# A change to a kernel

A Trainium2 kernel in raw Bass. Each change is traced through the code before it is run; then its result is given, and at the end why.

## The inputs

From the reference program:

~~~python
D_MODEL = 1024
BATCH = 1
SEQ = 1024
DEPTH = 2
DEC_BATCH = 8
DEC_SEQ = 4
PAST_LEN = 4096
PAGE_SIZE = 128
N_META = 16
N_AB = (DEPTH + 1) // 2
N_POOL = DEPTH // 2
H_A = 8
Q_LORA = 384
KV_LORA = 256
NOPE_DIM = 64
ROPE_DIM = 32
V_DIM = 64
ROPE_BASE = 10000.0
Q_BLOCK = 128
SM_SCALE = (NOPE_DIM + ROPE_DIM) ** -0.5
H_B = 8
N_B = 64
D_B = H_B * N_B
DECAY_LORA = 64
AAA_LORA = 64
GATE_LORA = 160
RWKV_IN = 3 * D_B + DECAY_LORA + AAA_LORA + GATE_LORA
MLA_IN = Q_LORA + KV_LORA + ROPE_DIM
N_IN = MLA_IN + RWKV_IN
D_MIX = H_A * V_DIM + D_B
GN_EPS = 64e-5
POOL_WINDOWS = (2, 4, 8, 16)
N_POOL_GROUPS = 4
POOL_GC = D_MODEL // N_POOL_GROUPS
W_MAX = 16
D_FF = 4 * D_MODEL
RMS_EPS = 1e-6
kernel_name = 'hybrid_mla_rwkv7_pool_step'
~~~

The reference program's inputs, by name, type and shape:

~~~text
x_prompt: float32 [1, 1024, 1024]
x_sample: float32 [8, 4, 1024]
cache_ckv: float32 [1, 320, 128, 256]
cache_kpe: float32 [1, 320, 128, 32]
page_table: int32 [8, 32]
state_wkv: float32 [1, 8, 8, 64, 64]
state_shift: float32 [1, 8, 1824]
state_pool: float32 [1, 8, 15, 1024]
meta_tokens: float32 [16, 1024]
g_mix_pre: float32 [2, 1024]
g_mix_post: float32 [2, 1024]
g_ffn_pre: float32 [2, 1024]
g_ffn_post: float32 [2, 1024]
w_in: float32 [1, 1024, 2496]
g_q: float32 [1, 384]
w_uq: float32 [1, 384, 768]
g_kv: float32 [1, 256]
w_uk: float32 [1, 256, 8, 64]
w_uv: float32 [1, 256, 8, 64]
mu_shift: float32 [1, 1824]
w0: float32 [1, 512]
w2: float32 [1, 64, 512]
a0: float32 [1, 512]
a2: float32 [1, 64, 512]
g2: float32 [1, 160, 512]
k_k: float32 [1, 512]
k_a: float32 [1, 512]
r_k: float32 [1, 8, 64]
ln_w: float32 [1, 512]
ln_b: float32 [1, 512]
w_out: float32 [1, 1024, 1024]
w_pool: float32 [1, 4, 256, 256]
pool_scale: float32 [1, 1024]
w_up: float32 [2, 1024, 4096]
w_down: float32 [2, 4096, 1024]
~~~

## The kernel

This version passes the check below. Parts that the changes do not touch are left out, as marked.

~~~python
from contextlib import ExitStack
import collections
import numpy as np
import concourse.bass as bass
from concourse import mybir
from concourse.alu_op_type import AluOpType as ALU
F32 = mybir.dt.float32
F32R = mybir.dt.float32r
ACT = mybir.ActivationFunctionType
AX = mybir.AxisListType
P = 128
D = 1024
KC = D // P
N_META, SEQ = 16, 1024
NP = N_META + SEQ
DB, DS = 8, 4
NS = DB * DS
PAD = 16
S0 = NP + PAD
TP = S0 + NS
TILES = [(0, 364), (364, 362), (726, 362)]
assert sum(n for _, n in TILES) == TP
# ... lines 23 to 25 left out
assert sum(n for _, n in CTILES) == TC
# ... lines 27 to 29 left out
def parts(n):
    at, c = CTILES[n]
# ... lines 32 to 34 left out
Q_LORA, KV_LORA, ROPE = 384, 256, 32
H, HD, PAIRS = 8, 64, 4
# ... lines 37 to 44 left out
Z_Q, Z_KV, Z_PE, Z_R, Z_K, Z_V, Z_WA, Z_G, NZ = 0, 3, 5, 6, 10, 14, 18, 19, 20
N_FB = 8
SLABS = N_FB * 8
# ... lines 48 to 55 left out
CH = 32
# ... lines 57 to 63 left out
NCONST, LATE = _at, CONSTS["ones"][0]
# ... lines 65 to 67 left out
        at, n = CONSTS[name]
# ... lines 69 to 98 left out
def rotary_tables():
    half = ROPE // 2
# ... lines 101 to 105 left out
class Counter:
    def __init__(self, nc, ctx, name):
        self.sem = ctx.enter_context(nc.semaphore(name))
        self.base = 0
    def at(self, n):
        return self.base + n
# ... lines 112 to 118 stand in the diff
def pair_weights(w):
    at = 3 * 2 * P
    return (w[:, 0:at].rearrange("p (k m) -> p k m", k=3), w[:, at:at + 2 * P].rearrange("p (k m) -> p k m", k=2),
            w[:, at + 2 * P:].rearrange("p (k m) -> p k m", k=2))
# ... lines 123 to 125 left out
    def link(self, instruction):
        self.n += 1
        instruction.then_inc(self.counter.sem, 1)
        self.engine.wait_ge(self.counter.sem, self.counter.at(self.start + self.n))
    def iteration(self, i, length):
        self.before, self.length = self.start + self.n, length
# ... lines 132 to 137 left out
def build(nc, io, stop_after=99):
    with ExitStack() as top:
        Program(nc, io, top).emit(stop_after)
class Program:
    def __init__(self, nc, io, top):
        self.nc, self.io, self.top = nc, io, top
        self.vec = self.sb(top, "vec", [P, NVEC])
        self.late = self.sb(top, "late_const", [P, NCONST - LATE])
        self.ps = top.enter_context(nc.psum_tensor("ps", [P, 8, 512], F32))
        self.counters, self.retired = {}, []
    def sb(self, ctx, name, shape, dt=F32, side="left"):
        return ctx.enter_context(self.nc.sbuf_tensor(name, shape, dt, side=side))
# ... lines 150 to 156 left out
        at = VECS[name][0] + k
        return self.vec[:, at:at + n]
    def c(self, name, rows=slice(0, P), lo=0, hi=None):
        at, n = CONSTS[name]
        of, at = (self.late, at - LATE) if at >= LATE else (self.const, at)
# ... lines 162 to 166 left out
    def project(self, z, h, last, shift, diff, w2a2):
        nc, ps, io = self.nc, self.ps, self.io
# ... lines 169 to 174 left out
        JOBS = [("pre", n) for n in range(3)] + [("q", n) for n in range(3)] + [("kv", n) for n in range(3)]
        CHUNKS = {"pre": KC, "q": 3, "kv": 2}
        FIRST = {"q": Z_Q, "kv": Z_KV}
# ... lines 178 to 180 left out
        with ExitStack() as ctx:
# ... lines 182 to 186 left out
            with nc.Block() as block:
                @block.sync
                def _(sp):
                    def slab(m):
                        if m >= 2:
                            sp.wait_ge(g["slab_tails"].sem, g["slab_tails"].at(m - 1))
                        sp.dma_start(raw[:, m % 2, :, :], io["w_in"][m:m + 1].rearrange("a p k m -> p (a k) m")).then_inc(landed[m % 2].sem, 16)
                    def x_tile(n):
                        at, c = CTILES[n]
                        sp.dma_start(x0[:, :, at:at + c], io["xc"][:, :, at:at + c]).then_inc(x_in[n].sem, 16)
                    sp.dma_start(self.vec[:, :], io["vec"]).then_inc(g["loaded"].sem, 16)
                    slab(0)
                    x_tile(0)
                    x_tile(1)
                    x_tile(2)
                    slab(1)
                    for to, of in ((self.late[:, :], io["const"][:, LATE:]), (shift[:, :, :], io["shift_in"]), (self.const[:, :], io["const"][:, 0:LATE]), (w2a2[:, :], io["w2a2"])):
                        sp.dma_start(to, of).then_inc(g["late_in"].sem, 16)
                    for m in range(2, NZ):
                        slab(m)
                @block.tensor
                def _(pe):
                    mm = nc.tensor.matmul
                    def sums(j):
# ... lines 211 to 245 left out
                def _(act):
# ... lines 247 to 298 left out
                def _(pool):
                    for m in range(NZ):
                        r = m % 2
                        pool.wait_ge(g["slab_heads"].sem, g["slab_heads"].at(m + 1))
                        nc.gpsimd.tensor_tensor(ring[r][:, 1, :, :], raw[:, r, :, :], ring[r][:, 0, :, :].bitcast(F32), ALU.subtract).then_inc(g["slab_tails"].sem, 1)
                @block.vector
                def _(dve):
# ... lines 306 to 317 left out
                    def keep(j):
# ... lines 319 to 325 left out
                        for k in range(CHUNKS[kind]):
                            for zc, tc, w in parts(n):
                                to = z[:, FIRST[kind] + k, zc:zc + w]
                                end = stt(out=to, in0=to, scalar=self.v("g_" + kind, k), in1=ps[:, 7, tc:tc + w], op0=ALU.mult, op1=ALU.mult)
                        end.then_inc(g["rstd_out"].sem, 1)
                    def evacuate(m, n):
                        at, c = CTILES[n]
                        dve.wait_ge(g["product"].sem, g["product"].at(tiles_before(m, n)))
                        for zc, tc, w in parts(n):
                            end = tt(z[:, m, zc:zc + w], ps[:, 3 * (m % 2) + n, tc:tc + w], rstd[:, at + tc:at + tc + w], ALU.mult)
                        end.then_inc(g["emptied"].sem, 1)
# ... lines 337 to 379 left out
    def rwkv(self, z, last, w2a2, pair_w, rope):
        nc, ps, io = self.nc, self.ps, self.io
        B_FULL = NP // P
        N_BLOCKS = B_FULL + 1
        LEVELS = 4
# ... lines 385 to 405 left out
        def rr(e):
            return slice(HD * e, HD * e + HD)
        with ExitStack() as ctx:
            def sb(name, shape):
                return self.sb(ctx, "rw_" + name, shape)
# ... lines 411 to 415 left out
            sw, a, kk, ksq, ke, cump, kp, bp, kpe, bpe = (work[:, n, :, :] for n in range(10))
# ... lines 417 to 421 left out
            MK, MB = sb("MK", [P, 2, PAIRS, 2, CH]), sb("MB", [P, 2, PAIRS, 2, CH])
            X, BT, PM = sb("X", [P, 2, 2, PAIRS, CH]), sb("BT", [P, LEVELS, 2, PAIRS, CH]), sb("PM", [P, 2, PAIRS, CH])
            TT, eye_end = sb("TT", [P, 4, PAIRS, HD]), sb("eye_end", [P, 4, PAIRS, HD])
            S = sb("S", [P, 4, PAIRS, HD])
# ... lines 426 to 450 left out
            with nc.Block() as block:
                @block.sync
                def _(sp):
                    for to, of in ((g2[:, :, :], "g2"), (lnw[:, :], "lnw"), (lnb[:, :], "lnb"), (S_s[:, :, :, :], "state")):
                        sp.dma_start(to, io[of]).then_inc(g["rw_loaded"].sem, 16)
                    sp.dma_start(io["shift"], last[:, :, :]).then_inc(g["rw_out"].sem, 16)
                    sp.dma_start(pair_w[:, :].unsqueeze(1), io["w_pair"][0:1].rearrange("a p m -> p a m")).then_inc(self.counter("pair_w").sem, 16)
                    sp.wait_ge(g["state"].sem, g["state"].at(4 * B_FULL + 1))
                    sp.dma_start(io["wkv_p"], S[:, (4 * B_FULL + 1) % 4, :, :]).then_inc(g["rw_out"].sem, 16)
                    sp.wait_ge(g["y_inside"].sem, g["y_inside"].at(N_BLOCKS))
                    sp.dma_start(rope[:, :, :], io["rope"]).then_inc(self.counter("rope_in").sem, 16)
                    sp.wait_ge(g["s_state"].sem, g["s_state"].at(PAIRS))
                    sp.dma_start(io["wkv_s"], S_s[:, :, :, :]).then_inc(g["rw_out"].sem, 16)
                    sp.wait_ge(g["rw_out"].sem, g["rw_out"].at(48))
# ... lines 465 to 489 left out
                            end = nc.tensor.transpose(pb(3, i)[:, p, :], o[0:w, 2 * p:2 * p + 2, :].rearrange("t e v -> t (e v)"), self.c("ident", slice(0, w), hi=w))
# ... lines 491 to 703 left out
                    pe.wait_ge(self.counter("pair_w").sem, self.counter("pair_w").at(16))
                    pe.wait_ge(g["s_state"].sem, g["s_state"].at(3))
                    for n in range(EARLY_JOBS):
                        self.pair_products(z, pair_w, JOBS[n], FIRST_BANKS[n]).then_inc(self.counter("proj").sem, 1)
# ... lines 708 to 784 left out
                            copy(PM[0:w, :, :, :].rearrange("t e p c -> t (e p c)"), ps[0:w, 4, 0:2 * P]).then_inc(g["p_out"].sem, 1)
# ... lines 786 to 843 left out
                def _(dve):
# ... lines 845 to 917 left out
                    def level_out(i, l):
# ... lines 919 to 921 left out
                        to = x if l < LEVELS else turned
# ... lines 923 to 1021 left out
                def _(pool):
# ... lines 1023 to 1070 left out
                    def bonus_of(i):
# ... lines 1072 to 1077 left out
                        tt(bonus_v[0:w, :, :], bonus_v[0:w, :, :], lnb[0:w, :].rearrange("p (h v) -> p h v", h=H), ALU.add).then_inc(g["bonus_v"].sem, 1)
# ... lines 1079 to 1099 left out
            for n in g:
                events = several.get(n, 1)
# ... lines 1102 to 1112 left out
    def pair_products(self, z, w, job, bank):
        mm, ps = self.nc.tensor.matmul, self.ps
        wq, wk, wv = pair_weights(w)
        what, e, half = job
        cols = slice(512 * half, 512 * half + 512)
        if what == "rest":
            C = REST.stop - REST.start
# ... lines 1120 to 1132 left out
        else:
            for j in range(4):
                at = N_META + P * (4 * half + j)
                for k in range(2):
                    end = mm(ps[:, bank, P * j:P * j + P], z[:, Z_KV + k, at:at + P], wv[:, k, :], start=(k == 0), stop=(k == 1))
        return end
# ... lines 1139 to 1175 stand in the diff
        def before(u):
            return max((v for v in range(u) if slots(u) & slots(v)), default=-1)
        STEP_OF = []
        for u in range(U):
            STEP_OF.append(max(u - AHEAD, before(u), STEP_OF[-1] if u else -1))
        def flips_v(u):
            return sum(kind(unit(v)[1]) == WIDE for v in range(u + 1))
        def ended(u):
            if not 0 <= u < U or unit(u)[2] == 0:
                return None
            p, b, _, _ = unit(u)
# ... lines 1187 to 1191 left out
        def queries(b):
            return slice(0, N_META) if b == 0 else slice(FIRST + P * (b - 1), FIRST + P * b)
        def rr(e):
            return slice(HD * e, HD * e + HD)
        def own_banks(b, e):
            if kind(b) == WIDE:
                return ps[:, 2 * e:2 * e + 2, :].rearrange("p a b -> p (a b)")
            return ps[:, 4 + e, :]
        def meta_place(b, e):
            if b == 8:
                return ps[:, 4 + e, 0:P]
            return own_banks(b, e)[:, P * b:P * b + P]
# ... lines 1204 to 1219 stand in the diff
                    sp.dma_start(io["ckv"], z[:, Z_KV:Z_KV + 2, :]).then_inc(g["latent_out"].sem, 16)
# ... lines 1221 to 1227 stand in the diff
                    sp.wait_ge(g["latent_out"].sem, g["latent_out"].at(32))
                @block.tensor
                def _(pe):
                    mm = nc.tensor.matmul
                    def project(p, n):
                        if n == 0:
# ... lines 1234 to 1241 stand in the diff
                        if before(u) >= 0:
                            pe.wait_ge(g["flip"].sem, g["flip"].at(before(u) + 1))
                            pe.wait_ge(g["flip_v"].sem, g["flip_v"].at(flips_v(before(u))))
                        if u == 0:
# ... lines 1246 to 1264 stand in the diff
                        pe.wait_ge(g["probs"].sem, g["probs"].at(u + 1))
                        of, ident = row(b, e, n), self.c("ident", slice(0, n), hi=n)
                        for j in range(b):
                            nc.tensor.transpose(own_banks(b, e)[:, P * j:P * j + n], of[:, P * j:P * j + P], ident)
                        nc.tensor.transpose(meta_place(b, e)[0:N_META, 0:n], of[:, P * b:P * b + N_META], ident).then_inc(g["flipped"].sem, 1)
                    def values(p, b, k):
                        n = P if b else N_META
                        pe.wait_ge(g["flip"].sem, g["flip"].at(end_of(p, b) + 1))
                        pe.wait_ge(g["flip_v"].sem, g["flip_v"].at(flips_v(end_of(p, b))))
                        if k:
                            pe.wait_ge(g["values_out"].sem, g["values_out"].at(k))
                        by = turned[kind(b)]
# ... lines 1277 to 1281 left out
                        end.then_inc(g["values"].sem, 1)
                    for n in range(EARLY_JOBS, NJ):
                        project(0, n)
                    for u in range(U):
                        if STEP_OF[u] < 0:
                            scores(u)
                    for s in range(U + 1):
                        if s < U:
                            turn(s)
                        if ended(s - 1):
                            values(*ended(s - 1))
# ... lines 1293 to 1300 stand in the diff
                    def evacuate(p, n):
                        what, e, half = JOBS[n]
# ... lines 1303 to 1331 stand in the diff
                        to = turned[kind(b)]
                        act.wait_ge(g["flipped"].sem, g["flipped"].at(u + 1))
                        k = last_block_of(kind(b), u)
                        if k is not None:
                            act.wait_ge(g["values"].sem, g["values"].at(k + 1))
                        m = min(b, 4)
                        if m:
                            end = copy(to[:, e, 0:m, :], own_banks(b, e)[:, 0:m * P].rearrange("p (a b) -> p a b", a=m))
                        if b < 4 or b == 8:
                            end = copy(to[0:N_META, e, b, 0:n], meta_place(b, e)[0:N_META, 0:n])
                        end.then_inc(g["flip"].sem, 1)
                    def exp(u):
# ... lines 1344 to 1350 left out
                        end = nc.scalar.activation(row(b, e, n)[:, 0:cols], own_banks(b, e)[0:n, 0:cols], ACT.Exp, bias=bias, scale=SM_SCALE,
                                                   accum_out=small(sums, b, e, n, 0, 1))
                        end.then_inc(g["exp_done"].sem, 1)
                    def out(p, b, k):
                        n = P if b else N_META
                        act.wait_ge(g["values"].sem, g["values"].at(k + 1))
                        copy(z[:, Z_K + p, queries(b)], out_place()[:, 0:n]).then_inc(g["values_out"].sem, 1)
                    copy(ident_r[:, :], self.c("ident"))
                    copy(causal_r[:, :], self.c("causal")).then_inc(g["masks"].sem, 1)
# ... lines 1360 to 1371 stand in the diff
                        if s < U:
                            flip(s)
                        if s + 2 < U:
# ... lines 1375 to 1384 stand in the diff
                def _(dve):
                    chain = Chain(dve, self.counter("dve_own"))
                    link = chain.link
# ... lines 1388 to 1403 stand in the diff
                            return
                        dve.wait_ge(g["flipped"].sem, g["flipped"].at(u + 1))
                        k = last_block_of(WIDE, u)
                        if k is not None:
                            dve.wait_ge(g["values"].sem, g["values"].at(k + 1))
                        if b > 4:
                            end = nc.vector.tensor_copy(turned[WIDE][:, e, 4:b, :], own_banks(b, e)[:, 4 * P:b * P].rearrange("p (a b) -> p a b", b=P))
                        if b < 8:
                            end = nc.vector.tensor_copy(turned[WIDE][0:N_META, e, b, 0:n], meta_place(b, e)[0:N_META, 0:n])
                        end.then_inc(g["flip_v"].sem, 1)
                    def neg_max(u):
                        p, b, e, n = unit(u)
                        dve.wait_ge(g["scores"].sem, g["scores"].at(u + 1))
# ... lines 1417 to 1423 left out
                        nc.vector.tensor_scalar(small(nm, b, e, n), top, -SM_SCALE, None, ALU.mult).then_inc(g["neg_max"].sem, 1)
                    def normalise(u):
                        p, b, e, n = unit(u)
                        dve.wait_ge(g["exp_done"].sem, g["exp_done"].at(u + 1))
                        total = small(sums, b, e, n, 0, 1)
                        if b == 8:
                            link(tt(total, total, small(sums, b, e, n, 1, 2), ALU.add))
                        link(nc.vector.reciprocal(small(rs, b, e, n), total))
                        of = row(b, e, n)[:, 0:P * b + N_META]
# ... lines 1433 to 1443 stand in the diff
                    for s in range(U):
                        if s + 1 < U:
                            normalise(s + 1)
# ... lines 1447 to 1456 stand in the diff
                g[n].passed(U)
    def sample_attention(self, z, qsn, qpe, kps, tables, later):
        nc, ps, io = self.nc, self.ps, self.io
# ... lines 1460 to 1463 left out
        QUARTERS, STEP = 4, 8
        STEPS = DB * QUARTERS
        SLOTS = 8
        LANES = range(0, STEP // 2), range(STEP // 2, STEP)
        pages_in = [[self.counter(f"pages_in{lane}_{r}") for r in range(SLOTS)] for lane in range(len(LANES))]
        ROW = KV_LORA + ROPE
        QR = H * DS
        KEYS = 2 * P
        with ExitStack() as ctx:
            def sb(name, shape, dt=F32):
                return self.sb(ctx, "sa_" + name, shape, dt)
            C = sb("C", [P, SLOTS, STEP, ROW])
# ... lines 1476 to 1480 left out
            mx, negm = sb("mx", [P, 2]), sb("negm", [P, 1])
# ... lines 1482 to 1497 left out
            number = {unit: n for n, unit in enumerate(units)}
# ... lines 1499 to 1512 left out
            def load(engine, t, lane):
                if t >= SLOTS:
                    engine.wait_ge(g["valued"].sem, g["valued"].at(t - SLOTS + 1))
                for at in range(LANES[lane].start, LANES[lane].stop, 4):
                    some = range(at, at + 4)
                    found = [engine.value_load(table[0:1, t * STEP + j:t * STEP + j + 1], min_val=0, max_val=POOL_PAGES - 1) for j in some]
                    for j, page in zip(some, found):
                        engine.dma_start(C[:, t % SLOTS, j:j + 1, :], io["pool"][bass.ds(page, 1)].rearrange("a p m -> p a m")).then_inc(pages_in[lane][t % SLOTS].sem, 16)
            with nc.Block() as block:
                @block.sync
                def _(sp):
                    sp.wait_ge(g["sa_in"].sem, g["sa_in"].at(64))
                    for t in range(STEPS):
                        load(sp, t, 0)
                    sp.wait_ge(g["valued"].sem, g["valued"].at(STEPS))
                    for n in range(2):
                        sp.dma_start(later.raws[n][:, :, :], io["w_out"][n:n + 1].rearrange("a p k m -> p (a k) m")).then_inc(self.counter(f"slab_in{n}").sem, 16)
                @block.gpsimd
                def _(pool):
                    pool.wait_ge(g["sa_in"].sem, g["sa_in"].at(64))
                    for t in range(STEPS):
                        load(pool, t, 1)
                @block.tensor
                def _(pe):
                    mm = nc.tensor.matmul
                    ident = self.c("ident")
# ... lines 1539 to 1557 left out
                            last = nc.tensor.transpose(ps[0:NS, bank, 0:QR], En[:, :], self.c("ident", slice(0, QR), hi=QR))
# ... lines 1559 to 1561 left out
                    def scores(t):
# ... lines 1563 to 1573 left out
                    def values(t, e):
# ... lines 1575 to 1620 left out
                    nc.tensor.transpose(ps[:, 1, 0:DB], dT[:, :], self.c("ident", slice(0, DB), hi=DB)).then_inc(g["w_turn"].sem, 1)
# ... lines 1622 to 1654 left out
                def place(copy, c, i, n, row):
                    to = qx[row:row + 32, c, n, :, :]
# ... lines 1657 to 1660 left out
                def _(act):
# ... lines 1662 to 1702 left out
                def _(dve):
# ... lines 1704 to 1738 left out
                    parts = dT[:, :].rearrange("b (c q) -> b c q", c=4)
# ... lines 1740 to 1773 left out
            def sb(name, shape, dt=F32, scope=ctx):
                return self.sb(scope, "ds_" + name, shape, dt)
# ... lines 1776 to 1818 left out
        at, c = CTILES[t]
        return z[:, (Z_K + k if k < PAIRS else Z_R + k - PAIRS), at:at + c]
    def z_tail(self, room, k, t):
        at, c = CTILES[t]
        return room.zl[:, k + PAIRS if k < PAIRS else k - PAIRS, at:at + c]
    def dense(self, z, room):
        nc, ps, io = self.nc, self.ps, self.io
# ... lines 1826 to 1833 left out
        PASSES = [(layer, group) for layer in range(2) for group in range(2)]
        UP, SL = 4, 8
        OUT_SLOTS = 3 * KC
        FIRST = {p: SLABS * n for n, p in enumerate(PASSES)}
# ... lines 1838 to 1853 left out
        number = {key: q for q, key in enumerate(products)}
# ... lines 1855 to 1871 left out
        events = [0]
# ... lines 1873 to 1883 left out
        h, sq, u, wp, rl, zl, zh, x, y, raws, split, rstd, r4, carry, sa, sbb, ext, wa, wb, full = room
        with ExitStack() as ctx:
# ... lines 1886 to 1892 left out
            with nc.Block() as block:
# ... lines 1894 to 2049 left out
                def _(act):
# ... lines 2051 to 2075 left out
                    def heads(layer, t, j, ks):
# ... lines 2077 to 2164 left out
                def _(pool):
                    add = nc.gpsimd.tensor_tensor
                    for n in range(OUT_SLOTS):
                        t, k = divmod(n, KC)
                        pool.wait_ge(g["slab_tails"].sem, g["slab_tails"].at(n + 1))
                        pool.dma_start(x[:, k, cols(t)], io["xc"][:, k, cols(t)]).then_inc(x_in[t].sem, 16)
                        if t < 2:
                            pool.wait_ge(g["z_head"].sem, g["z_head"].at(KC + n + 1))
                            add(z_tail(k, t + 1), z_rows(k, t + 1), zh[t + 1][:, k, :].bitcast(F32), ALU.subtract).then_inc(g["z_tail_pool"].sem, 1)
                    for j in range(6, 18):
                        c = wide(tile_of(j))
                        for part in range(4):
                            pool.wait_ge(g["squared"].sem, g["squared"].at(4 * j + part + 1))
                            if part:
                                pool.wait_ge(g["added"].sem, g["added"].at(added_at(j, part - 1)))
                                add(sq[1][:, 0, 0:c], sq[1][:, 0, 0:c], sq[1][:, 1, 0:c], ALU.add).then_inc(g["added"].sem, 1)
                                pool.wait_ge(g["added"].sem, g["added"].at(added_at(j, part) - 1))
                            with_part = sq[1][:, 0, 0:c] if part else sq[0][:, 1, 0:c]
                            add(sq[0][:, 0, 0:c], sq[0][:, 0, 0:c], with_part, ALU.add).then_inc(g["added"].sem, 1)
                    n = POST_NUMBER[LAST(2)]
                    for k in range(1, KC, 2):
                        pool.wait_ge(g["scaled"].sem, g["scaled"].at(KC * n + k + 1))
                        add(x[:, k, cols(2)], x[:, k, cols(2)], y[:, k, cols(2)], ALU.add).then_inc(g["x_late"].sem, 1)
                @block.vector
                def _(dve):
# ... lines 2190 to 2245 left out
                    def window_sums(t, grp):
# ... lines 2247 to 2250 left out
                        src, to, other = ext[t][:, ks, :], wa[t], wb[t]
                        ssrc, sto, sother = full[:, ks], sa[:, :, :, :], sbb[:, :, :, :]
                        for step in range(grp + 1):
# ... lines 2254 to 2260 left out
                            src, to, other = to, other, to
                            ssrc, sto, sother = sto, sother, sto
                        return src, ssrc
                    def pool(t, grp, src, ssrc):
# ... lines 2265 to 2274 left out
                        stt(out=y[:, ks, at + skip:at + own[t]], in0=src[:, :, KEPT + skip:], scalar=1.0 / w, in1=ext[t][:, ks, KEPT + skip:],
                            op0=ALU.mult, op1=ALU.subtract).then_inc(g["pooled"].sem, 1)
# ... lines 2277 to 2330 left out
                    for i in range(N_SLABS):
# ... lines 2332 to 2335 left out
                        for q, half, n, bank, before in uses[i]:
# ... lines 2337 to 2347 left out
                            else:
                                tt(y[:, m, cols(n)], y[:, m, cols(n)], ps[:, bank, 0:c], ALU.add).then_inc(g["emptied"].sem, 1)
                        if r < UP:
                            for n in GROUPS[group]:
                                e = up_number[i, n]
                                dve.wait_ge(g["u_head"].sem, g["u_head"].at(e + 1))
                                tt(u[:, 1, r, u_cols(n)], rl[:, e % 2, 0:wide(n)], u[:, 0, r, u_cols(n)].bitcast(F32), ALU.subtract).then_inc(g["u_tail"].sem, 1)
# ... lines 2355 to 2360 left out
    def emit(self, stop_after):
        HELD = PAIRS * NS + DB * H * DS + NS + DB * N_PAGES + PAIRS * KV_LORA + 2 * H * HD + DB * NS
        for lane in range(2):
            for r in range(8):
                self.counter(f"pages_in{lane}_{r}")
# ... lines 2366 to 2371 stand in the diff
            last = self.sb(mix, "last", [P, 15, 1 + DB])
            w2a2 = self.sb(mix, "w2a2", [P, D_B])
            with ExitStack() as inner:
                h = self.sb(inner, "h0", [P, 2, KC, TC], F32R, side="right")
                shift = self.sb(inner, "shift_rows", [P, 15, DB], side="right")
                diff = self.sb(inner, "diff", [P, 1, TP], side="right")
                self.project(z, h, last, shift, diff, w2a2)
            if stop_after == 1:
                return
            with ExitStack() as inner:
# ... lines 2382 to 2388 stand in the diff
                qsn = self.sb(inner, "qsn", [P, PAIRS, NS])
                qpe = self.sb(inner, "qpe", [ROPE, DB, H, DS])
                kps = self.sb(inner, "kps", [ROPE, NS])
# ... lines 2392 to 2394 left out
                self.prompt_attention(z, pair_w, qsn, qpe, kps, (table[:, :], wukT[:, :, :], wuv[:, :, :], mask[:, :, :]), room)
# ... lines 2396 to 2401 left out
def lay_out(i):
# ... lines 2403 to 2413 left out
    half = ROPE // 2
# ... lines 2415 to 2422 left out
    passes = []
# ... lines 2424 to 2431 left out
        at, n = VECS[name]
# ... lines 2433 to 2447 left out
    for name, of in (("lnw", "ln_w"), ("lnb", "ln_b")):
# ... lines 2449 to 2471 left out
def kernel(**inputs):
# ... lines 2473 to 2476 left out
    io = {k: nc.dram_tensor(k + "_dram", a.shape, mybir.dt.from_np(a.dtype), kind="ExternalInput").ap() for k, a in arrays.items()}
    for k, shape in OUTS.items():
        io[k] = nc.dram_tensor(k + "_dram", shape, F32, kind="ExternalOutput").ap()
# ... lines 2480 to 2498 left out
~~~

## The check

Each version is built for the chip and then run in the instruction-level simulator with its race detector on. The run must end, and the outputs must be finite and agree with the reference within bounds. A version can fail by a data race, a semaphore race, a deadlock, NaN or inf, wrong values, a read of memory that it has not written, or a refusal by the build. The simulator fills memory that was never written with NaN and refuses most reads of bytes that still belong to an earlier tile.

## Change 1, to the kernel above

~~~diff
--- before.py
+++ after.py
@@ -112,7 +112,7 @@
     def passed(self, n):
         self.base += n
 DenseRoom = collections.namedtuple("DenseRoom", "h sq u wp rl zl zh x y raws split rstd r4 carry sa sbb ext wa wb full")
-JOBS = [("q", e, half) for e in range(2) for half in range(2)] + [("rest", 0, 0), ("k", 0, 0), ("k", 0, 1), ("v", 0, 0), ("v", 0, 1)]
+JOBS = [("rest", 0, 0)] + [("q", e, half) for e in range(2) for half in range(2)] + [("k", 0, 0), ("k", 0, 1), ("v", 0, 0), ("v", 0, 1)]
 NJ, EARLY_JOBS = len(JOBS), 3
 FIRST_BANKS = (2, 4, 5, 6, 7, 0, 1, 3, 2)
 REST = slice(8 * P, TP)
@@ -1139,37 +1139,36 @@
     def attention_room(self, ctx):
         def sb(name, shape, dt=F32):
             return self.sb(ctx, "pa_" + name, shape, dt)
-        room = {"QT": sb("QT", [P, 2, 2, TP]), "KT": sb("KT", [96, 2, 2, TP]), "V": sb("V", [P, 2, 9, P]),
-                "ident": sb("ident", [P, P], F32R), "causal": sb("causal", [P, P], F32R), "mx": sb("mx", [P, 4, 2]), "sums": sb("sums", [P, 4, 2]),
-                "nm": sb("nm", [P, 4]), "rs": sb("rs", [P, 4])}
-        sb("between", [P, 120])
-        return room | {"rope": sb("rope", [P, 2, TP]), "rot": sb("rot", [P, TP]), "E_wide": sb("E_wide", [P, 2, 8 * P + N_META]),
-                       "E_narrow": sb("E_narrow", [P, 2, 3 * P + N_META]), "PT_wide": sb("PT_wide", [P, 2, 9, P]), "PT_narrow": sb("PT_narrow", [P, 2, 4, P])}
+        part = [P, 2, 2, NP]
+        room = {"QL": sb("QL", part, F32R), "KH": sb("KH", part, F32R), "E_wide": sb("E_wide", [P, 2, 8 * P + N_META]), "E_narrow": sb("E_narrow", [P, 2, 3 * P + N_META]),
+                "ident": sb("ident", [P, P], F32R), "mx": sb("mx", [P, 4, 2]), "sums": sb("sums", [P, 4, 2]), "nm": sb("nm", [P, 4]), "rs": sb("rs", [P, 4])}
+        sb("between", [P, 64])
+        return room | {"rope": sb("rope", [P, 2, TP]), "rot": sb("rot", [P, TP]), "KL": sb("KL", part, F32R), "V": sb("V", [P, 2, 9, P]),
+                       "PT_wide": sb("PT_wide", [P, 2, 9, P]), "PT_narrow": sb("PT_narrow", [P, 2, 4, P]), "causal": sb("causal", [P, P], F32R)}
     def prompt_attention(self, z, w, qsn, qpe, kps, tables, room):
         nc, ps, io = self.nc, self.ps, self.io
         names = ("rope_in", "kpe_done", "masks", "pair_w", "proj", "proj_out", "q_rot", "q_left", "scores", "neg_max", "exp_done", "probs",
-                 "flipped", "flip", "flip_v", "values", "values_out", "latent_out")
+                 "flipped", "flip", "flip_v", "values", "values_out", "latent_out", "kpe_low", "kpe_low_pool", "k_low", "q_head", "q_low")
         g = {n: self.counter(n) for n in names}
         FIRST, NB, AHEAD = N_META, 9, 3
         PAIR_UNITS = [(b, e) for bs in ((8,), (7, 1), (6, 2), (5, 3), (4, 0)) for e in range(2) for b in bs]
         N, U = len(PAIR_UNITS), len(PAIR_UNITS) * PAIRS
         BLOCKS = [b for b, e in PAIR_UNITS if e]
         WIDE, NARROW = range(2)
-        JOB_AT, ROTATE_AT, LEFT_AT = {}, {}, {}
-        for p in range(1, PAIRS):
-            for n, o in enumerate((-3, -2, -1, 1, 2, 4, 6, 8, 10)):
-                at = max(N * (p - 1) + o, 0)
-                JOB_AT.setdefault(at, []).append((p, n))
-                if JOBS[n][0] in ("rest", "q"):
-                    ROTATE_AT.setdefault(at + 1, []).append((p, n))
-                if JOBS[n][0] == "rest":
-                    LEFT_AT[at + 2] = p
+        JOB_AT = dict(zip((0, 1, 2, 3, 4, 6, 8, 10, 12), range(NJ)))
+        HEAD_AT = {s + 2: n for s, n in JOB_AT.items() if JOBS[n][0] in ("rest", "q")}
+        ROTATE_AT = {s + 1: n for s, n in JOB_AT.items() if JOBS[n][0] in ("rest", "q")}
         def unit(u):
             p, i = divmod(u, N)
             b, e = PAIR_UNITS[i]
             return p, b, e, (P if b else N_META)
         def kind(b):
             return WIDE if b >= 4 else NARROW
+        KEY_JOBS = [n for n, job in enumerate(JOBS) if job[0] in ("rest", "k")]
+        LOW_AT = {s + 1: n for s, n in JOB_AT.items() if n in KEY_JOBS}
+        K_JOBS = sum(job[0] in ("rest", "k") for job in JOBS)
+        def k_jobs(n):
+            return sum(job[0] in ("rest", "k") for job in JOBS[:n])
         def slots(u):
             _, b, e, _ = unit(u)
             return {(WIDE, e), (NARROW, e)} if b == 8 else {(kind(b), e)}
@@ -1204,16 +1203,22 @@
         def out_place():
             return ps[:, 6, 0:P]
         C = REST.stop - REST.start
-        rope, QT, KT, rot, V = (room[n] for n in ("rope", "QT", "KT", "rot", "V"))
+        rope, rot, V, QH, QL, KH, KL = (room[n] for n in ("rope", "rot", "V", "QH", "QL", "KH", "KL"))
+        QT = z[:, Z_WA:NZ, :]
+        kpe = room["E_wide"][64:96, :, :].rearrange("p e t -> p (e t)")[:, 0:TP]
+        PROMPT_REST = slice(REST.start, NP)
         rows, turned = [room["E_wide"], room["E_narrow"]], [room["PT_wide"], room["PT_narrow"]]
         ident_r, causal_r, mx, sums, nm, rs = (room[n] for n in ("ident", "causal", "mx", "sums", "nm", "rs"))
         with ExitStack() as ctx:
-            self.sb(ctx, "pa_held", [P, 20880])
+            self.sb(ctx, "pa_held", [P, 24600])
             def small(t, b, e, n, lo=0, hi=None):
                 at = 2 * kind(b) + e
                 return t[0:n, at, lo:hi] if hi is not None else t[0:n, at:at + 1]
             def row(b, e, n):
                 return rows[kind(b)][0:n, e, :]
+            def piece(n):
+                what, e, half = JOBS[n]
+                return (slice(0, 2), PROMPT_REST) if what == "rest" else (slice(e, e + 1), slice(512 * half, 512 * half + 512))
             with nc.Block() as block:
                 @block.sync
                 def _(sp):
@@ -1221,7 +1226,7 @@
                     for to, of in zip(tables, ("table", "w_ukT", "w_uv", "new_mask")):
                         sp.dma_start(to, io[of]).then_inc(self.counter("sa_in").sem, 16)
                     sp.wait_ge(g["kpe_done"].sem, g["kpe_done"].at(1))
-                    sp.dma_start(io["kpe"], KT[64:96, 0, 0, :]).then_inc(g["latent_out"].sem, 16)
+                    sp.dma_start(io["kpe"], kpe).then_inc(g["latent_out"].sem, 16)
                     for p in range(1, PAIRS):
                         sp.wait_ge(g["proj"].sem, g["proj"].at(NJ * p))
                         sp.dma_start(w[:, :].unsqueeze(1), io["w_pair"][p:p + 1].rearrange("a p m -> p a m")).then_inc(g["pair_w"].sem, 16)
@@ -1234,8 +1239,10 @@
                             pe.wait_ge(g["pair_w"].sem, g["pair_w"].at(16 * (p + 1)))
                         if p:
                             pe.wait_ge(g["proj_out"].sem, g["proj_out"].at(NJ * p + n))
+                            pe.wait_ge(g["k_low"].sem, g["k_low"].at(K_JOBS * p + k_jobs(n)))
                         elif n == 8:
                             pe.wait_ge(g["proj_out"].sem, g["proj_out"].at(1))
+                            pe.wait_ge(g["k_low"].sem, g["k_low"].at(1))
                         self.pair_products(z, w, JOBS[n], 7 if p else FIRST_BANKS[n]).then_inc(g["proj"].sem, 1)
                     def scores(u):
                         p, b, e, n = unit(u)
@@ -1246,19 +1253,22 @@
                             pe.wait_ge(g["kpe_done"].sem, g["kpe_done"].at(2))
                             pe.wait_ge(g["masks"].sem, g["masks"].at(1))
                         if u % N == 0:
-                            pe.wait_ge(g["q_rot"].sem, g["q_rot"].at(5 * p + 5))
+                            low = g["kpe_low_pool" if p else "kpe_low"]
+                            pe.wait_ge(low.sem, low.at(1))
+                            pe.wait_ge(g["q_low"].sem, g["q_low"].at(5 * p + 5))
+                            pe.wait_ge(g["k_low"].sem, g["k_low"].at(K_JOBS * p + K_JOBS))
                             pe.wait_ge(g["proj_out"].sem, g["proj_out"].at(NJ * p + NJ))
-                        q, keys, to = QT[0:96, p % 2, e, queries(b)], KT[:, p % 2, e, :], own_banks(b, e)
-                        full = P * (b - 1)
-                        for at in range(0, full, 512):
-                            c = min(512, full - at)
-                            mm(to[0:n, at:at + c], q, keys[:, FIRST + at:FIRST + at + c], start=True, stop=True)
+                        to, meta = own_banks(b, e), meta_place(b, e)[0:n, 0:N_META]
+                        parts = [(at, min(512, P * b - at)) for at in range(0, P * b, 512)]
+                        for i, (of, by) in enumerate(((QH, KH), (QH, KL), (QL, KH))):
+                            q, keys = of[0:96, p % 2, e, queries(b)], by[0:96, p % 2, e, :]
+                            for at, c in parts:
+                                mm(to[0:n, at:at + c], q, keys[:, FIRST + at:FIRST + at + c], start=(i == 0), stop=(i == 2 and at + c < P * b))
+                            end = mm(meta, q, keys[:, 0:N_META], start=(i == 0), stop=(i == 2 and b > 0))
                         if b:
-                            mm(to[0:n, full:full + P], q, keys[:, queries(b)], start=True, stop=False)
-                            mm(to[0:n, full:full + P], ident_r[:, :], causal_r[:, :], start=False, stop=True)
-                        end = mm(meta_place(b, e)[0:n, 0:N_META], q, keys[:, 0:N_META], start=True, stop=(b > 0))
-                        if b == 0:
-                            end = mm(meta_place(b, e)[0:n, 0:N_META], ident_r[:, 0:n], causal_r[:, 0:n], start=False, stop=True)
+                            end = mm(to[0:n, P * (b - 1):P * b], ident_r[:, :], causal_r[:, :], start=False, stop=True)
+                        else:
+                            end = mm(meta, ident_r[:, 0:n], causal_r[:, 0:n], start=False, stop=True)
                         end.then_inc(g["scores"].sem, 1)
                     def turn(u):
                         p, b, e, n = unit(u)
@@ -1293,8 +1303,8 @@
                         for u in range(U):
                             if STEP_OF[u] == s:
                                 scores(u)
-                        for job in JOB_AT.get(s, ()):
-                            project(*job)
+                        if s // N + 1 < PAIRS and s % N in JOB_AT:
+                            project(s // N + 1, JOB_AT[s % N])
                 @block.scalar
                 def _(act):
                     copy = nc.scalar.copy
@@ -1303,29 +1313,32 @@
                         bank, buf = 7 if p else FIRST_BANKS[n], p % 2
                         if n == 0 and p >= 2:
                             act.wait_ge(g["q_left"].sem, g["q_left"].at(p - 1))
-                            act.wait_ge(g["scores"].sem, g["scores"].at(N * (p - 1)))
-                        if what == "rest" and p >= 2:
-                            act.wait_ge(g["values"].sem, g["values"].at(NB * (p - 1)))
+                        if p and what in ("rest", "q"):
+                            act.wait_ge(g["q_low"].sem, g["q_low"].at(5 * (p - 1) + n + 1))
                         act.wait_ge(g["proj"].sem, g["proj"].at(NJ * p + n + 1))
                         cols = slice(512 * half, 512 * half + 512)
                         if what == "rest":
-                            copy(QT[:, buf, :, REST], ps[:, bank, 0:2 * C].rearrange("p (e t) -> p e t", e=2))
+                            copy(QT[:, :, REST], ps[:, bank, 0:2 * C].rearrange("p (e t) -> p e t", e=2))
                             for e in range(2):
-                                copy(KT[0:64, buf, e, REST], ps[rr(e), bank, 2 * C:3 * C])
+                                copy(KH[0:64, buf, e, PROMPT_REST], ps[rr(e), bank, 2 * C:2 * C + N_META])
                             end = copy(V[0:N_META, buf, 0, :], ps[0:N_META, bank, 2 * P:3 * P])
                         elif what == "q":
-                            end = copy(QT[:, buf, e, cols], ps[:, bank, :])
+                            end = copy(QT[:, e, cols], ps[:, bank, :])
                         elif what == "k":
                             for e in range(2):
-                                end = copy(KT[0:64, buf, e, cols], ps[rr(e), bank, :])
+                                end = copy(KH[0:64, buf, e, cols], ps[rr(e), bank, :])
                         else:
                             end = copy(V[:, buf, 4 * half + 1:4 * half + 5, :], ps[:, bank, :].rearrange("p (a b) -> p a b", b=P))
                         end.then_inc(g["proj_out"].sem, 1)
+                    def query_head(p, n):
+                        heads, cols = piece(n)
+                        act.wait_ge(g["q_rot"].sem, g["q_rot"].at(5 * p + n + 1))
+                        copy(QH[0:96, p % 2, heads, cols], QT[0:96, heads, cols]).then_inc(g["q_head"].sem, 1)
                     def queries_left(p):
-                        act.wait_ge(g["q_rot"].sem, g["q_rot"].at(5 * p + 5))
+                        act.wait_ge(g["q_rot"].sem, g["q_rot"].at(5 * p + 1))
                         for e in range(2):
-                            copy(qsn[rr(e), p, :], QT[0:64, p % 2, e, S0:TP])
-                            end = copy(qpe[:, :, 2 * p + e, :], QT[64:96, p % 2, e, S0:TP].rearrange("p (b t) -> p b t", b=DB))
+                            copy(qsn[rr(e), p, :], QT[0:64, e, S0:TP])
+                            end = copy(qpe[:, :, 2 * p + e, :], QT[64:96, e, S0:TP].rearrange("p (b t) -> p b t", b=DB))
                         end.then_inc(g["q_left"].sem, 1)
                     def flip(u):
                         p, b, e, n = unit(u)
@@ -1360,12 +1373,19 @@
                     for n in range(5):
                         evacuate(0, n)
                     act.wait_ge(g["kpe_done"].sem, g["kpe_done"].at(1))
-                    for buf, e in ((0, 1), (1, 0), (1, 1)):
-                        copy(KT[64:96, buf, e, :], KT[64:96, 0, 0, :])
-                    copy(kps[:, :], KT[64:96, 0, 0, S0:TP]).then_inc(g["kpe_done"].sem, 1)
+                    for buf in range(2):
+                        for e in range(2):
+                            end = copy(KH[64:96, buf, e, :], kpe[:, 0:NP])
+                        end.then_inc(g["kpe_done"].sem, 1)
                     for n in range(5, NJ):
                         evacuate(0, n)
+                    for n in range(5):
+                        query_head(0, n)
+                    copy(kps[:, :], kpe[:, S0:TP])
                     queries_left(0)
+                    act.wait_ge(g["latent_out"].sem, g["latent_out"].at(32))
+                    act.wait_ge(g["kpe_low"].sem, g["kpe_low"].at(1))
+                    act.wait_ge(g["kpe_low_pool"].sem, g["kpe_low_pool"].at(1))
                     exp(0)
                     exp(1)
                     for s in range(U + 1):
@@ -1375,10 +1395,13 @@
                             exp(s + 2)
                         if ended(s - 1):
                             out(*ended(s - 1))
-                        for job in JOB_AT.get(s, ()):
-                            evacuate(*job)
-                        if s in LEFT_AT:
-                            queries_left(LEFT_AT[s])
+                        if s // N + 1 < PAIRS:
+                            if s % N in JOB_AT:
+                                evacuate(s // N + 1, JOB_AT[s % N])
+                            if s % N in HEAD_AT:
+                                query_head(s // N + 1, HEAD_AT[s % N])
+                            if s % N == 3:
+                                queries_left(s // N + 1)
                     act.wait_ge(g["values_out"].sem, g["values_out"].at(PAIRS * NB))
                     act.wait_ge(g["q_left"].sem, g["q_left"].at(PAIRS))
                 @block.vector
@@ -1388,16 +1411,24 @@
                     tt = nc.vector.tensor_tensor
                     def rotate(p, n):
                         what, e, half = JOBS[n]
-                        buf, number = p % 2, 5 * p + n
+                        number = 5 * p + n
                         heads, cols = (slice(0, 2), REST) if what == "rest" else (slice(e, e + 1), slice(512 * half, 512 * half + 512))
                         over = [32, heads.stop - heads.start, cols.stop - cols.start]
                         by = [rope[of, i, cols].unsqueeze(1).to_broadcast(over) for i, of in ((0, slice(64, 96)), (1, slice(96, 128)))]
                         to = rot[64:96, 0:over[1] * over[2]].rearrange("p (e t) -> p e t", e=over[1])
                         dve.wait_ge(g["proj_out"].sem, g["proj_out"].at(NJ * p + n + 1))
-                        tt(to, QT[96:128, buf, heads, cols], by[1], ALU.mult)
-                        link(tt(QT[64:96, buf, heads, cols], QT[64:96, buf, heads, cols], by[0], ALU.mult))
-                        tt(QT[64:96, buf, heads, cols], QT[64:96, buf, heads, cols], to, ALU.add).then_inc(g["q_rot"].sem, 1)
+                        tt(to, QT[96:128, heads, cols], by[1], ALU.mult)
+                        link(tt(QT[64:96, heads, cols], QT[64:96, heads, cols], by[0], ALU.mult))
+                        tt(QT[64:96, heads, cols], QT[64:96, heads, cols], to, ALU.add).then_inc(g["q_rot"].sem, 1)
                         dve.wait_ge(g["q_rot"].sem, g["q_rot"].at(number + 1))
+                    def key_low(p, n):
+                        what, _, half = JOBS[n]
+                        bank, buf = 7 if p else FIRST_BANKS[n], p % 2
+                        cols, at = (PROMPT_REST, 2 * C) if what == "rest" else (slice(512 * half, 512 * half + 512), 0)
+                        dve.wait_ge(g["proj_out"].sem, g["proj_out"].at(NJ * p + n + 1))
+                        for e in range(2):
+                            end = tt(KL[0:64, buf, e, cols], ps[rr(e), bank, at:at + cols.stop - cols.start], KH[0:64, buf, e, cols].bitcast(F32), ALU.subtract)
+                        end.then_inc(g["k_low"].sem, 1)
                     def flip_late(u):
                         p, b, e, n = unit(u)
                         if kind(b) != WIDE:
@@ -1433,11 +1464,17 @@
                         nc.vector.tensor_scalar(of, of, small(rs, b, e, n), None, ALU.mult).then_inc(g["probs"].sem, 1)
                     dve.wait_ge(g["rope_in"].sem, g["rope_in"].at(16))
                     tt(rot[64:96, :], z[0:32, Z_PE, :], rope[0:32, 0, :], ALU.mult)
-                    link(tt(KT[64:96, 0, 0, :], z[64:96, Z_PE, :], rope[64:96, 1, :], ALU.mult))
-                    tt(KT[64:96, 0, 0, :], KT[64:96, 0, 0, :], rot[64:96, :], ALU.add).then_inc(g["kpe_done"].sem, 1)
+                    link(tt(kpe, z[64:96, Z_PE, :], rope[64:96, 1, :], ALU.mult))
+                    tt(kpe, kpe, rot[64:96, :], ALU.add).then_inc(g["kpe_done"].sem, 1)
                     dve.wait_ge(g["kpe_done"].sem, g["kpe_done"].at(1))
                     for n in range(5):
                         rotate(0, n)
+                    dve.wait_ge(g["kpe_done"].sem, g["kpe_done"].at(2))
+                    for e in range(2):
+                        end = tt(KL[64:96, 0, e, :], kpe[:, 0:NP], KH[64:96, 0, e, :].bitcast(F32), ALU.subtract)
+                    end.then_inc(g["kpe_low"].sem, 1)
+                    for n in KEY_JOBS:
+                        key_low(0, n)
                     neg_max(0)
                     neg_max(1)
                     normalise(0)
@@ -1447,10 +1484,25 @@
                         flip_late(s)
                         if s + 2 < U:
                             neg_max(s + 2)
-                        for job in ROTATE_AT.get(s, ()):
-                            rotate(*job)
+                        if s // N + 1 < PAIRS and s % N in LOW_AT:
+                            key_low(s // N + 1, LOW_AT[s % N])
+                        if s // N + 1 < PAIRS and s % N in ROTATE_AT:
+                            rotate(s // N + 1, ROTATE_AT[s % N])
                     chain.close()
-            for n, events in (("rope_in", 16), ("kpe_done", 2), ("masks", 1), ("pair_w", 16 * PAIRS), ("proj", NJ * PAIRS), ("proj_out", NJ * PAIRS), ("q_rot", 5 * PAIRS),
+                @block.gpsimd
+                def _(pool):
+                    tt = nc.gpsimd.tensor_tensor
+                    pool.wait_ge(g["kpe_done"].sem, g["kpe_done"].at(3))
+                    for e in range(2):
+                        end = tt(KL[64:96, 1, e, :], kpe[:, 0:NP], KH[64:96, 1, e, :].bitcast(F32), ALU.subtract)
+                    end.then_inc(g["kpe_low_pool"].sem, 1)
+                    pool.wait_ge(g["kpe_low_pool"].sem, g["kpe_low_pool"].at(1))
+                    for p in range(PAIRS):
+                        for n in range(5):
+                            heads, cols = piece(n)
+                            pool.wait_ge(g["q_head"].sem, g["q_head"].at(5 * p + n + 1))
+                            tt(QL[0:96, p % 2, heads, cols], QT[0:96, heads, cols], QH[0:96, p % 2, heads, cols].bitcast(F32), ALU.subtract).then_inc(g["q_low"].sem, 1)
+            for n, events in (("rope_in", 16), ("kpe_done", 3), ("kpe_low", 1), ("kpe_low_pool", 1), ("k_low", K_JOBS * PAIRS), ("q_head", 5 * PAIRS), ("q_low", 5 * PAIRS), ("masks", 1), ("pair_w", 16 * PAIRS), ("proj", NJ * PAIRS), ("proj_out", NJ * PAIRS), ("q_rot", 5 * PAIRS),
                               ("q_left", PAIRS), ("latent_out", 32), ("flip", U), ("flip_v", flips_v(U - 1)), ("values", NB * PAIRS), ("values_out", NB * PAIRS)):
                 g[n].passed(events)
             for n in ("scores", "neg_max", "exp_done", "probs", "flipped"):
@@ -2366,6 +2418,9 @@
         for t in range(3):
             self.counter(f"x_in{t}_of_dense")
         dense_room = self.dense_room()
+        with ExitStack() as under_z:
+            self.sb(under_z, "under_queries", [P, Z_V, TP])
+            query_heads = self.sb(under_z, "pa_QH", [P, 2, 2, TP], F32R)
         with ExitStack() as mix:
             z = self.sb(mix, "z", [P, NZ, TP])
             self.const = self.sb(mix, "const", [P, LATE])
@@ -2382,7 +2437,7 @@
                 pair_w = self.sb(inner, "pair_w", [P, 10 * P])
                 with ExitStack() as ahead:
                     self.sb(ahead, "under_room", [P, HELD])
-                    room = self.attention_room(ahead)
+                    room = self.attention_room(ahead) | {"QH": query_heads}
                 self.rwkv(z, last, w2a2, pair_w, room["rope"])
                 if stop_after == 2:
                     return
~~~

### Trace

1. Diff, hunk by hunk.
- `JOBS`: "rest" becomes job 0, the q jobs 1–4; `FIRST_BANKS` is unchanged.
- `attention_room`: new tiles and order; QL, KH, KL are F32R `[P,2,2,NP]`.
- Schedules: `JOB_AT`, `HEAD_AT`, `ROTATE_AT`, `LOW_AT` indexed by `s % N`.
- Views: `QT` becomes z rows 18–19, `kpe` is E_wide rows 64:96, `pa_held` is 24600.
- PE: `project` waits on `k_low`; `scores` does three products per region.
- Act: `evacuate` loses its scores and values waits and gains `q_low`; `query_head` is new.
- DVE: `key_low` and `kpe_low`. Pool: a new block with `kpe_low_pool` and `q_low`.
- `emit`: `pa_QH` is laid under z.

2. Jobs and first banks. Rest goes to bank 2, q to 4, 5, 6, 7, k to 0, 1, v to 3 and 2. Job 8 reuses bank 2. Is job 0 fully read by then? `proj_out.at(1)` covers Act's copies and `k_low.at(1)` covers DVE's `key_low(0, 0)`. DVE reaches that after five rotations and `kpe_done.at(2)`, none of which needs job 8, so the wait is both sufficient and reachable.

3. Room size, in fp32 words. 4160+4160+2080+800+128+24+64 = 11416 places rope; then 2176+1088+4160+2304+2304+1024+128 gives 24600, equal to `pa_held`. The old sum is 20880, also equal to its constant. Rope moves from 11408 to 11416. What the recurrence keeps there is in left-out lines, as are the const and vec sizes, so neither that overlap nor the SBUF total can be decided.

4. QH under z. `under_queries` takes Z_V = 14 rows of 1088, and QH takes 4×1088 words, exactly rows 14–17 (Z_V). QT uses rows 18–19. The printed attention code touches Z_Q, Z_KV, Z_PE and Z_K+p (10–13); none meets QH or QT. `z_rows` later uses Z_K and Z_R. The first write to QH is `query_head`, before any score.

5. `kpe` in E_wide. Does `exp(0)` overwrite it too early? Its readers are the DMA, Act's copies, DVE and Pool. Act waits `latent_out.at(32)`, `kpe_low.at(1)` and `kpe_low_pool.at(1)` before `exp(0)`; the copy to kps precedes it on Act. `kpe_done` rises 1 (DVE), then 2 and 3 (Act, only after seeing 1), so no wait has a second possible meaning. Pool waits for 3 and needs nothing later, hence no cycle.

6. Removed waits. N = 18. For p = 2, `evacuate(2, 0)` comes at s = 18 and overwrites buffer 0 of KH and V. At that step Act has already run `out(*ended(17))`, which waits for the ninth values event of pair 0, and `exp` of units past 17, whose scores follow pair 0's on PE. The Trainium skill's tensor-engine page states that matmuls complete in program order. Buffer reuse is covered.

7. Single-buffered QT. `evacuate(1, 0)` waits `q_low.at(1)`, so Pool's read of job 0 is over; `q_low` also follows `q_head` and `q_rot`. Is `queries_left(p-1)` finished? For p = 2 the printed count is only `at(1)`, but pair 1's call at s = 3 precedes s = 18 on Act, and Act has since waited on `flipped` counts that depend on its own later exps. The order holds.

8. Bank 7 for p ≥ 1. For p = 1, n = 6, PE waits `proj_out` 9+6 and `k_low` 3+2. DVE's `key_low` itself waits for Act's evacuation, so Act and DVE do not read the bank together. `key_low` has one PSUM and one SBUF input, 64 partitions: legal. Pool's operands are all SBUF.

9. The score groups. The new loop is `for i in range(3)`: all parts, then meta, each with `start=(i == 0)`. Which banks do these regions occupy? `own_banks` for a wide block spans banks 2e and 2e+1; a narrow one is bank 4+e; `meta_place` is column P*b there except for b = 8.
- Unit 0, b = 8, e = 0: parts are (0,512) in bank 0 and (512,512) in bank 1; meta is in bank 4. Each group has a bank alone.
- b = 7, e = 0 (unit 2): parts (0,512) in bank 0, (512,384) in bank 1 columns 0–383; meta is at 896, bank 1 columns 384–399. Two groups share bank 1.
- b = 4: part fills bank 0; meta is at 512, bank 1. Separate.
- b = 1, narrow: part columns 0–127 of bank 4, meta columns 128–143 of bank 4. Shared.

10. Does sharing matter when the columns are disjoint? The old code ran one region's group to `stop=True` before meta began, so no later addition fell on the cleared bits. Now, for b = 7, i = 0 issues the part at 512 with start, then meta with start in the same bank, and i = 1 returns to the part with start False. The Trainium skill's PSUM page says a first matmul clears the written bits over the whole 2 KiB bank on the quadrants it writes, and a later matmul without the flag overwrites where the bit is clear, with no error. Meta has n = 128 output partitions, all four quadrants.

11. Following it through for b = 7: after i = 0 the bits of bank 1 columns 0–383 are clear. At i = 1, QH·KL overwrites QH·KH there and sets the bits; i = 2 adds QL·KH, then the causal product adds to the last 128 columns. The main product is lost; only the small correction terms remain. Keys 512–895 therefore score nearly zero while keys 0–511 keep full scores. Meta itself keeps its three products, as nothing starts after it. The same happens for b = 5 and 6 in bank 2e+1 and for b = 1, 2, 3 over their whole key range. Blocks 0, 4 and 8 are intact.

12. Later consequences. On a chip, `neg_max`, `exp` and `normalise` run on finite scores, so probabilities are finite but wrong for six of nine blocks, in every head and pair. No semaphore changes and each read column has been written.

13. Weighing. The unsettled places are rope's 8-word shift and the SBUF total, both dependent on left-out lines and without a printed failure. The bank clearing is certain on every schedule, since PE's program order fixes it. The forecast is a run that ends, finite, with the prompt attention output far from the reference.

Verdict before the run: it gives wrong values (chance of passing: 5 in 100).

### Result

The version failed with a data race.

~~~text
RaceCondition: Single-core race (core 0)
WRITE(pa_E_wide) without proper synchronization with prior op READ(pa_E_wide) which is Activation instruction #437, but this WRITE is only synchronized with Activation instructions through #436.
Prior Instruction I-12522 : ACT TensorCopy out=[dt.float32@kps_set:[[32, 32], [1, 32]]] in=[dt.float32@pa_E_wide_set+134176:[[2080, 32], [1, 32]]] 
Current Instruction I-12536 : ACT Activation out=[dt.float32@pa_E_wide_set+1040:[[2080, 128], [1, 1024]], dt.float32@pa_sums_set+2:[[8, 128], [1, 1]]] in=[dt.float32@ps_set+1024:[[4096, 128], [1, 1024]], dt.float32@pa_nm_set+1:[[4, 128], [1, 1]], 0.10206207261596575, 0] func=ActivationFunctionType.Exp  update:S[p_out]++1
~~~

## Trying a fix

Prior I-12522, Activation #437, is `copy(kps[:, :], kpe[:, S0:TP])`: offset 134176 = 64 × 2080 + 1056. Current I-12536, offset 1040, is `exp(1)`, whose row starts in columns that this copy reads. Its waits reach Act only through #436, likely the last `query_head`. Aliasing `kpe` onto `E_wide` set this off; issue order on Act does not supply completion. Waiting on `q_left` 1, raised after the copy, covers it and `queries_left(0)`. Single-buffered `QT` leaves the same slip in `evacuate`: `evacuate(p, 0)` must follow `queries_left(p - 1)`, count p, but the line waits for p - 1 and skips p = 1. Steps 10 and 11 found a separate fault, meta's `start` in a bank with an open group; each region's group must finish first.

~~~diff
--- before.py
+++ after.py
@@ -1261,12 +1261,13 @@
                         to, meta = own_banks(b, e), meta_place(b, e)[0:n, 0:N_META]
                         parts = [(at, min(512, P * b - at)) for at in range(0, P * b, 512)]
-                        for i, (of, by) in enumerate(((QH, KH), (QH, KL), (QL, KH))):
-                            q, keys = of[0:96, p % 2, e, queries(b)], by[0:96, p % 2, e, :]
-                            for at, c in parts:
+                        products = [(of[0:96, p % 2, e, queries(b)], by[0:96, p % 2, e, :]) for of, by in ((QH, KH), (QH, KL), (QL, KH))]
+                        for at, c in parts:
+                            for i, (q, keys) in enumerate(products):
                                 mm(to[0:n, at:at + c], q, keys[:, FIRST + at:FIRST + at + c], start=(i == 0), stop=(i == 2 and at + c < P * b))
+                        if b:
+                            mm(to[0:n, P * (b - 1):P * b], ident_r[:, :], causal_r[:, :], start=False, stop=True)
+                        for i, (q, keys) in enumerate(products):
                             end = mm(meta, q, keys[:, 0:N_META], start=(i == 0), stop=(i == 2 and b > 0))
-                        if b:
-                            end = mm(to[0:n, P * (b - 1):P * b], ident_r[:, :], causal_r[:, :], start=False, stop=True)
-                        else:
+                        if b == 0:
                             end = mm(meta, ident_r[:, 0:n], causal_r[:, 0:n], start=False, stop=True)
                         end.then_inc(g["scores"].sem, 1)
@@ -1312,6 +1313,6 @@
                         what, e, half = JOBS[n]
                         bank, buf = 7 if p else FIRST_BANKS[n], p % 2
-                        if n == 0 and p >= 2:
-                            act.wait_ge(g["q_left"].sem, g["q_left"].at(p - 1))
+                        if n == 0 and p:
+                            act.wait_ge(g["q_left"].sem, g["q_left"].at(p))
                         if p and what in ("rest", "q"):
                             act.wait_ge(g["q_low"].sem, g["q_low"].at(5 * (p - 1) + n + 1))
@@ -1385,4 +1386,5 @@
                     queries_left(0)
                     act.wait_ge(g["latent_out"].sem, g["latent_out"].at(32))
+                    act.wait_ge(g["q_left"].sem, g["q_left"].at(1))
                     act.wait_ge(g["kpe_low"].sem, g["kpe_low"].at(1))
                     act.wait_ge(g["kpe_low_pool"].sem, g["kpe_low_pool"].at(1))
~~~

Both `q_left` waits count increments that Act issued earlier, so they add no cycle, and the next increment comes after each wait. Every score region now ends its group, the causal product included, before meta starts in the same bank. Counts of `scores` and tile sizes stay as they were. The risk left is a further race or a bound missed that the first stop hid, since the run never got past `exp(1)`. Chance of passing: 80 in 100.

The patched version passed the check.

The run bears out that ordering `exp(1)` after the kps copy ends the race; the patched version was not run on a chip. The patch cures it but holds `exp(0)` behind `queries_left(0)` as well. "Starts in columns that this copy reads" is false: the row starts at flat column 1040, the copy reads 1056 to 1087. The `q_left` wait in `evacuate` adds nothing missing at any p, and "leaves the same slip" is false: before `evacuate(p, 0)`, `flip` on Act has waited for a `flipped` event that follows an exp issued after `queries_left(p - 1)`; for p = 1 the chain is `exp(0)`, `normalise(0)`, `turn(0)`, `flip(0)`. No run tested the `evacuate` and score hunks alone.

## Why change 1 failed

The rule comes from the message: the checker does not take Act's program order as ordering a later write after an earlier read. An increment on the read or on a later compute instruction must reach the writer through a wait, or an explicit drain on Act must stand between the two. Before the change the kps copy read `KT`, which no exp writes, and ended in `.then_inc(g["kpe_done"].sem, 1)`.

On a chip this pair is likely harmless (not run): the Trainium skill's PSUM page calls ScalarE's queue strict FIFO, its ScalarE page gives about 93 ns of overlap, and four copies and `exp(0)` lie between. No page promises the order outright.

The trace in hindsight. Step 5 went wrong. It listed Act among `kpe`'s readers, then settled that copy with "the copy to kps precedes it on Act", taking queue order for completion. The three waits it quoted cover the DMA, DVE and Pool; none counts that Act copy, which has no `then_inc`.

Steps 9 to 11 hold by the code and the PSUM page. The simulator stopped earlier, so no run showed that fault. The patched version does not have it: for b > 0 each other region finishes its products, and the causal product, before meta starts; block 0 has only the meta region. Step 13's forecast of a run that ends falls with step 5.

To carry over. When a change makes one buffer serve as scratch and then as a later output, follow each earlier read, including reads on the writing engine itself, to an increment that the writer waits for or, for reads on the writing engine, to an explicit drain; this checker does not accept program order on Act in its place.
